# A change to a kernel

A Trainium2 kernel in raw Bass. Each change is traced through the code before it is run; then its result is given, and at the end why.

## The inputs

From the reference program:

~~~python
D_MODEL = 2048
BATCH = 1
SEQ = 256
DEPTH = 1
D_CONV = D_MODEL // 2
CONV_GROUPS = 16
CONV_WIDTH = 3
D_ATTN = D_MODEL - D_CONV
N_HEADS = 8
HEAD_DIM = D_ATTN // N_HEADS
D_MIX = D_CONV + D_ATTN
D_IN = 4 * D_CONV + 4 * D_ATTN
MOBA_BLOCK = 256
MOBA_TOPK = 3
Q_CHUNK = 64
EPS = 1e-6
CTX_LEN = 256
GRID_W = 64
HEAD_DIM_2 = 64
N_Q_HEADS = D_MODEL // (2 * HEAD_DIM_2)
N_KV_HEADS = N_Q_HEADS // 4
ATTN_WIDTH = N_Q_HEADS * HEAD_DIM_2
KV_WIDTH = N_KV_HEADS * HEAD_DIM_2
POOL_WINDOWS = (2, 4, 8, 16)
POOL_GROUPS = len(POOL_WINDOWS)
POOL_WIDTH = D_MODEL - ATTN_WIDTH
POOL_GROUP_DIM = POOL_WIDTH // POOL_GROUPS
MIX_WIDTH = ATTN_WIDTH + POOL_WIDTH
IN_WIDTH = ATTN_WIDTH + 2 * KV_WIDTH + POOL_WIDTH
D_FF = 4 * D_MODEL
WINDOW = 128
BLOCK = 128
ROPE_BASE = 10000.0
N_MOD = 6
NEG_INF = -1e30
_drawn_inputs = setup_inputs
def setup_inputs(seed=0):
    out = dict(first_inputs(seed))
    for name, value in second_inputs(seed + 1).items():
        if name != "x":
            out[name + "_2"] = value
    return out
def setup_inputs(seed=0):
    import zlib
    import numpy as np
    out = dict(_drawn_inputs(seed))
    spreads = {}
    factors = {'ctx_2': 4.045,
     'norm_attn_w_2': 8.0,
     'norm_mlp_w_2': 7.36,
     'attn_sink_2': 8.0,
     'pool_scale_2': 3.065,
     'final_norm_w_2': 2.915}
    for name, (base, spread) in spreads.items():
        noise = np.random.default_rng([zlib.crc32(name.encode()), seed]).standard_normal(out[name].shape)
        drawn = base * np.exp(spread * noise) if base else spread * noise
        out[name] = __import__('jax').numpy.asarray(drawn.astype(out[name].dtype))
    for name, factor in factors.items():
        out[name] = (out[name] * factor).astype(out[name].dtype)
    return out
~~~

## The kernel

This version passes the check below. Parts that the changes do not touch are left out, as marked.

~~~python
from contextlib import ExitStack, contextmanager
import numpy as np
import concourse.bass as bass
from concourse import mybir
ALU = mybir.AluOpType
ACT = mybir.ActivationFunctionType
AX = mybir.AxisListType
F32 = mybir.dt.float32
F32R = mybir.dt.float32r
BF16 = mybir.dt.bfloat16
P = 128
T = 256
D = 2048
KT = D // P
# ... lines 15 to 18 left out
HEADS = 8
CONV_TILES = 8
UNITS_IN, UNITS_OUT = 64, 16
UNITS_KV, UNITS_Q, UNITS_U = 8, 8, 8
MLP_GROUPS = 4
U_OUT1 = UNITS_IN
U_KV = U_OUT1 + UNITS_OUT
U_Q = U_KV + UNITS_KV
U_POOL = U_Q + UNITS_Q
U_OUT2 = U_POOL + UNITS_U
U_MLP = U_OUT2 + UNITS_OUT
UNITS = U_MLP + MLP_GROUPS * 2 * KT
RING = 4
WINDOWS = (2, 4, 8, 16)
PAD = 8
# ... lines 34 to 41 left out
ADA_TILES = 96
SH_A, SC_A, G_A, SH_M, SC_M, G_M = range(0, ADA_TILES, KT)
LAPS = {
    "act heads": {"hi_done": 8, "head": 1, "probs_ready": 1, "v_copied": 1, "p_copied": 1, "sum": 2, "sq_ready": 2, "head_copied": 1, "z_exp": 1},
    "act conv": {"hi_done": 8, "nt": 1, "nt_hi": 1, "x_new": 1, "sum": 1, "sq_ready": 1, "z_exp": 1},
    "act w_out": {"nt": 4, "nt_hi": 4, "sqs": 4, "sq_ready": 4, "hi_done": 8},
    "act q": {"p_turned": 4, "p_copied": 4, "hi_done": 4, "values": 2, "nt_hi": 2, "tile": 2, "es_ready": 2, "probs_ready": 8},
    "act w_out_2": {"sqs": 4, "sq_ready": 4, "hi_done": 8},
# ... lines 50 to 57 stand in the diff
    "dve up": {"seq": 2, "lo_done": 4, "nt": 2, "inB": 2},
    "dve down": {"lo_done": 4},
    "dve last down": {"seq": 2, "lo_done": 4, "sqs": 2, "sq_added": 2},
}
class Turns:
    def __init__(self):
        self.base, self.i, self.per, self.local = {}, None, {}, {}
    def value(self, name, back=0):
# ... lines 66 to 77 left out
    def lap(self, eng, n, name):
        self._close()
        per = LAPS.get(name, {})
        with eng.Fori(0, n) as i:
            self.i, self.per = i, per
            yield i
        assert self.local == per, (name, self.local)
        for name, count in per.items():
            self.base[name] = self.base.get(name, 0) + n * count
        self.i, self.per, self.local = None, {}, {}
def program(nc, t_in, out):
    with ExitStack() as ctx:
        def sb(name, shape, dt=F32):
            return ctx.enter_context(nc.sbuf_tensor(name, shape, dt))
        def sem(name):
            return ctx.enter_context(nc.semaphore(name))
        resid = sb("resid", [P, KT, T])
        actA = sb("actA", [P, KT, 2 * T], F32R)
        actB = sb("actB", [P, KT, 2 * T], F32R)
# ... lines 97 to 99 left out
        ada_raw = sb("ada_raw", [P, 2, 4, 512])
        vec = sb("vec", [P, NVEC])
        adav = sb("adav", [P, 2, ADA_TILES])
        scale_a = sb("scale_a", [P, 2, KT])
        scale_m = sb("scale_m", [P, KT])
        ident = sb("ident", [P, P])
        ones = sb("ones", [P, P])
# ... lines 107 to 112 stand in the diff
        ms = sb("ms", [P, 4])
        rr = sb("rr", [P, 4])
        neg_half = sb("neg_half", [P, 4])
        sqsum = sb("sqsum", [P, T])
        t4 = sb("t4", [P, 4, T])
# ... lines 118 to 123 stand in the diff
        qg, kn, ze = (W[:, i * T:(i + 1) * T] for i in range(4, 7))
        Vt1 = W[:, 1792:2048]
# ... lines 126 to 136 left out
        with nc.sbuf_tensor("x_tok", [P, 2, D], F32) as x_tok, nc.sbuf_tensor("ctx_tok", [P, 2, D], F32) as ctx_tok:
            pass
        with nc.sbuf_tensor("mix1", [P, 4, 8, T], F32) as mix1:
            pass
        y_attn, z_attn, y_conv, z_conv = (mix1[:, i] for i in range(4))
        with nc.sbuf_tensor("actC", [P, KT, 2 * T], F32R) as actC:
            pass
        with nc.sbuf_tensor("blk2", [P, 8192], F32) as blk2:
# ... lines 145 to 157 left out
        ADA = ctx.enter_context(nc.psum_tensor("ADA", [P, 512], F32))
        M = ctx.enter_context(nc.psum_tensor("M", [P, 512], F32))
        S = [ctx.enter_context(nc.psum_tensor(f"S{i}", [P, 512], F32)) for i in range(4)]
# ... lines 161 to 166 stand in the diff
        tok_in, ctxtok_in, resid_in, pool_in, blk2_in = (
            sem(n) for n in ("tok_in", "ctxtok_in", "resid_in", "pool_in", "blk2_in"))
        raw_full = [sem(f"raw_full{i}") for i in range(RING)]
        ada_full = [sem(f"ada_full{i}") for i in range(2)]
        ctx_full = [sem(f"ctx_full{i}") for i in range(4)]
        hi_done = sem("hi_done")
        lo_done = sem("lo_done")
        w_used = sem("w_used")
# ... lines 175 to 180 stand in the diff
        sum_ready = sem("sum_ready")
        sum_taken = sem("sum_taken")
        sq_added = sem("sq_added")
        x_new = sem("x_new")
        c_exp, es_ready = sem("c_exp"), sem("es_ready")
        ms_ready = sem("ms_ready")
        rstd_ready = sem("rstd_ready")
        diag_ready = sem("diag_ready")
        bc_ready = sem("bc_ready")
        nt_ready = sem("nt_ready")
        nt_hi = sem("nt_hi")
        inA, inB, inC = sem("inA"), sem("inB"), sem("inC")
        c_ready, scale_ready = sem("c_ready"), sem("scale_ready")
        const_ready = sem("const_ready")
        scores_ready, negmax_ready, probs_ready, probs_scaled = (sem(n) for n in (
# ... lines 196 to 199 left out
        qk_ready, z_exp, z_used = sem("qk_ready"), sem("z_exp"), sem("z_used")
# ... lines 201 to 206 left out
        block = ctx.enter_context(nc.Block())
        @block.sync
        def _(sp):
            stream, ada_w = t_in["stream"], t_in["w_ada"]
            def weight(slot, n, first=False):
                row = n if isinstance(n, int) else sp.snap(n)
                if not first:
                    free = n - 3 if isinstance(n, int) else sp.snap(n - 3)
# ... lines 215 to 227 stand in the diff
            sp.dma_start(maskb[:], t_in["masks"]).then_inc(small_in, 16)
            sp.dma_start(resid[:], t_in["xT"]).then_inc(resid_in, 16)
# ... lines 230 to 263 stand in the diff
            sp.wait_ge(out_sent, 64)
        def one(i, add=0):
            return slice(i + add, i + add + 1) if isinstance(i, int) else bass.ds(i + add if add else i, 1)
        class At:
            def __init__(self, base, per=0, i=0):
                self.base, self.per, self.i = base, per, i
            def unit(self, j, add=0, times=1):
                v = (self.base + j) * times + add
                return v if isinstance(self.i, int) and not self.i else self.i * (self.per * times) + v
            def loads(self, j, half):
                v = self.base // 2 + 2 + (2 * j + half) // 4
                return v if isinstance(self.i, int) and not self.i else self.i * (self.per // 2) + v
        @block.gpsimd
        def _(pool):
# ... lines 278 to 294 left out
            with pool.Fori(0, 3) as i:
                for s in range(4):
                    pool.wait_ge(inC, i * 4 + s + 1)
                    pool.dma_start(ctx_raw[:, s:s + 1], t_in["ctxT"][:, bass.ds(i * 4 + 4 + s, 1)]).then_inc(ctx_full[s], 16)
            power(13)
            pool.wait_ge(w_used, 2 * U_KV + 8)
            pool.dma_start(inv_count, t_in["inv_count"]).then_inc(blk2_in, 16)
# ... lines 302 to 308 stand in the diff
            power(15)
        @block.tensor
        def _(pe):
            turn = Turns()
            def half_unit(at, j, half, x, ready=None, ready_base=0):
                slot = (2 * j + half) % RING
                pe.wait_ge(lo_done, at.unit(j, 1 + half, 2))
                if half == 0 and not (isinstance(at.i, int) and at.base + j < 2):
                    pe.wait_ge(evac_done, at.unit(j, -1))
                bank = G[j % 2][:, 0:T]
                for n in range(KT // 2):
                    k = half * KT // 2 + n
                    if ready is not None:
                        pe.wait_ge(ready, ready_base + k + 1)
                    cols = slice(n * P, (n + 1) * P)
                    pe.matmul(bank, hi[:, slot, cols], x[:, k, 0:T], start=(k == 0), stop=False, skip_group_check=True)
                    pe.matmul(bank, lo[:, slot, cols], x[:, k, 0:T], start=False, stop=False, skip_group_check=True)
                    m = pe.matmul(bank, hi[:, slot, cols], x[:, k, T:2 * T], start=False, stop=(k == KT - 1),
                                  skip_group_check=True)
                m.then_inc(w_used, 1)
            def unit(at, j, x, ready=None, ready_base=0, ada=None):
                half_unit(at, j, 0, x, ready, ready_base)
                if ada is not None:
                    if ada % KT == 0 and ada > 0:
                        ada_turn()
                    else:
                        ada_rows(ada)
                half_unit(at, j, 1, x, ready, ready_base)
                if ada is not None and ada % KT == 0 and ada > 0:
                    ada_rows(ada)
            def ada_rows(n):
                block, k = divmod(n, KT)
                if n == 0:
# ... lines 342 to 350 stand in the diff
                pe.wait_ge(ada_copied, turn.next("block"))
                for m in range(4):
# ... lines 353 to 358 stand in the diff
                n = turn.next("sum", 1)
                if not (isinstance(n, int) and n == 0):
                    pe.wait_ge(sum_taken, n)
                for c, x in enumerate(tiles):
                    m = pe.matmul(SUMS[:, c:c + 1], x, ones[:, 0:1], start=(c == 0), stop=(c == len(tiles) - 1),
                                  skip_group_check=True)
# ... lines 365 to 368 left out
            def head_scores():
# ... lines 370 to 373 left out
                pe.matmul(S[0][:, T:3 * P], maskb[:, 0], maskb[:, 1], start=False, stop=True,
                          skip_group_check=True).then_inc(scores_ready, 1)
# ... lines 376 to 382 left out
            def head_values():
# ... lines 384 to 386 left out
                pe.matmul(S[3][:, P:T], Vt1[:, P:T], PT1[:, T:3 * P], start=False, stop=True,
                          skip_group_check=True).then_inc(head_ready, 1)
            ss0 = [sq[:, 0, 0:P], sq[:, 0, P:T]]
            ss1 = [sq[:, 1, 0:P], sq[:, 1, P:T]]
# ... lines 391 to 422 stand in the diff
                if tail:
                    broadcast()
# ... lines 425 to 429 left out
                    broadcast(CTX_BC)
            for h in range(CONV_TILES):
# ... lines 432 to 438 stand in the diff
                token_sums(ssum, wait_sq=False)
            def turn_values(y, evacuated, copied):
                pe.wait_ge(evac_done, evacuated)
                pe.wait_ge(v_copied, copied)
                pe.transpose(S[2][:, 0:P], y[:, 0:P], ident[:])
                pe.transpose(S[2][:, P:T], y[:, P:T], ident[:]).then_inc(v_turned, 1)
            def rotate(y, evacuated):
                pe.wait_ge(evac_done, evacuated)
                n = turn.next("rot", 1)
                if not (isinstance(n, int) and n == 0):
# ... lines 449 to 462 stand in the diff
            turn_values(y2[:, 1], U_KV + 4, 9)
            unit(at, 5, actA)
# ... lines 465 to 490 left out
            def tile_values(s):
# ... lines 492 to 495 left out
                pe.wait_ge(rope_done, turn.value("rot"))
                for k in range(4):
                    v = V2 if k < 2 else Vc
                    for h in range(2):
                        g = 128 * s + 64 * h
# ... lines 501 to 507 stand in the diff
                if last:
# ... lines 509 to 517 stand in the diff
                    tile_scores(1 - s)
            turn.base["scaled"] = HEADS
# ... lines 520 to 540 stand in the diff
                if g == 0:
                    pe.wait_ge(pool_in, 16)
                else:
                    pe.wait_ge(inB, KT + 8 + 2 * g)
# ... lines 545 to 568 left out
            for g in range(MLP_GROUPS):
                base = U_MLP + 2 * KT * g
                pair_units(8, base, actA, inA if g == 0 else None, 2 * KT)
# ... lines 572 to 577 stand in the diff
        def _(act):
            turn = Turns()
            def own(event):
                act.wait_ge(event, turn.next(event.name))
            def copy(dst, src):
                return act.activation(dst, src, ACT.Copy)
            def split(at, j, half=1):
                slot = (2 * j + half) % RING
                act.wait_ge(raw_full[slot], at.loads(j, half) * 16)
                act.wait_ge(w_used, at.unit(j, 1 + half, 2))
                copy(hi[:, slot], raw[:, slot]).then_inc(hi_done, 1)
                own(hi_done)
            def evacuated(at, j):
                act.wait_ge(evac_done, at.unit(j, 1))
# ... lines 592 to 597 left out
            def ada_copy(block):
                act.wait_ge(ada_used, (block + 1) * KT)
                copy(adas, ADA[:]).then_inc(ada_copied, 1)
                own(ada_copied)
# ... lines 602 to 710 left out
            act.wait_ge(ctxtok_in, 16)
            for t in range(2):
# ... lines 713 to 729 stand in the diff
            def square(at, j, src):
                n = turn.next("sqs")
                evacuated(at, j)
                act.wait_ge(sq_added, n)
                act.activation(src[0], src[1], ACT.Square).then_inc(sq_ready, 1)
                own(sq_ready)
            def out_body(at, i, ctx_too):
                for j in range(4):
                    u = bass.ds(i * 4 + j, 1)
                    split(at, j, 0)
                    if ctx_too:
# ... lines 741 to 750 stand in the diff
                own(v_copied)
            at = At(U_KV)
# ... lines 753 to 804 left out
            with turn.lap(act, 3, "act q") as i:
                at = At(U_Q + 2, 2, i)
                slot(at, 0, y2[:, 0], True, True, bass.ds(i, 1), roped=i * 2 + 3)
                slot(at, 1, y2[:, 1], True, True, bass.ds(i + 4, 1), roped=i * 2 + 4)
# ... lines 809 to 815 stand in the diff
                for m in range(2):
                    high(actB[:, 8 + 2 * g + m, 0:T], t4[:, m])
# ... lines 818 to 852 left out
        def _(dve):
            turn = Turns()
            turn.base[sq_added.name] = 2
            def own(event):
                dve.wait_ge(event, turn.next(event.name))
            BC3 = BC.rearrange("p (a t) -> p a t", a=1)
            CTX_BC3 = CTX_BC.rearrange("p (a t) -> p a t", a=1)
            def seq(ins):
                ins.then_inc(dve_seq, 1)
                dve.wait_ge(dve_seq, turn.next("seq"))
            def tt(dst, a, b, op):
                return dve.tensor_tensor(dst, a, b, op)
            def split(at, j, half=1):
                slot = (2 * j + half) % RING
                dve.wait_ge(hi_done, at.unit(j, 5 + half, 2))
                tt(lo[:, slot], raw[:, slot], hi[:, slot], ALU.subtract).then_inc(lo_done, 1)
                own(lo_done)
# ... lines 870 to 873 left out
            def evacuated(at, j):
                dve.wait_ge(evac_done, at.unit(j, 1))
            def low(dst_hi, dst_lo, src, done):
                dve.wait_ge(nt_hi, turn.next("nt"))
                tt(dst_lo, src, dst_hi, ALU.subtract).then_inc(done, 1)
                own(done)
# ... lines 880 to 896 left out
            def norm_tiles(first, n, gain, shift, src=resid):
                for k in range(first, first + n):
                    ins = dve.scalar_tensor_tensor(t4[:, k % 4], src[:, k], gain(k), BC, ALU.mult, ALU.mult)
# ... lines 900 to 908 left out
            def col(name, k=0, n=1):
                a = VEC[name]
                return vec[:, a + k:a + k + n] if isinstance(k, int) else vec[:, bass.ds(k + a, n)]
            def silu(dst):
                dve.wait_ge(z_exp, turn.next("z"))
                seq(dve.tensor_scalar(ze, ze, 1.0, None, ALU.add))
# ... lines 915 to 922 stand in the diff
                    ins = tt(adav[:, r, tiles].rearrange("p (m g) -> p m g", m=4), both[:, r],
# ... lines 924 to 929 stand in the diff
                seq(dve.reduce_max(sm[:, 1:2], S[0][:, P:3 * P], AX.X))
                dve.scalar_tensor_tensor(sm[:, 2:4], sm[:, 0:2], -1.0, sm[:, 4:6], ALU.mult, ALU.mult).then_inc(negmax_ready, 1)
                own(negmax_ready)
            def head_scale():
                dve.wait_ge(probs_ready, turn.value("head"))
                seq(dve.reciprocal(sm[:, 8:10], sm[:, 6:8]))
# ... lines 936 to 952 stand in the diff
                dve.wait_ge(sum_taken, turn.value("sum"))
# ... lines 954 to 959 left out
                dve.wait_ge(bc_ready, turn.value("norm"))
                dve.scalar_tensor_tensor(kn, yk, col("k_gain"), BC, ALU.mult, ALU.mult).then_inc(qk_ready, 1)
                own(qk_ready)
                split(at, 3)
# ... lines 964 to 978 stand in the diff
                split(at, 0)
                if i is not None:
# ... lines 981 to 984 left out
                evacuated(at, 1)
                tt(upad[:, 2:2 + T], yk, yq, ALU.mult)
# ... lines 987 to 992 stand in the diff
                seq(dve.scalar_tensor_tensor(qg, upad[:, 1:1 + T], cw[:, 1:2], qg, ALU.mult, ALU.add))
                seq(dve.scalar_tensor_tensor(qg, upad[:, 2:2 + T], cw[:, 2:3], qg, ALU.mult, ALU.add))
                y = y_conv[:, one(j)]
                tt(y, qg.rearrange("p (a t) -> p a t", a=1), yv.rearrange("p (a t) -> p a t", a=1), ALU.mult).then_inc(x_new, 1)
# ... lines 997 to 1001 left out
                if tail:
                    take_sums(ss[:, 4:6], SUMS[:, 0:2])
                    dve.wait_ge(sum_taken, turn.value("sum"))
# ... lines 1005 to 1010 stand in the diff
            dve.wait_ge(small_in, 96)
# ... lines 1012 to 1022 left out
            for r in range(2):
                tt(cpad[:, :, 6 + r], col("c", KT * r, KT), sm[:, KT * r:KT * (r + 1)], ALU.mult).then_inc(c_ready, 1)
                own(c_ready)
            dve.wait_ge(resid_in, 16)
# ... lines 1027 to 1052 stand in the diff
            mean_square(ss[:, 6:8], CONV_TILES * P)
            diagonal(0)
            dve.wait_ge(bc_ready, turn.value("norm"))
            for b in range(4):
                for k in (2 * b, 2 * b + 1):
                    u, m = k % 2, 1 + k % 2
                    seq(dve.scalar_tensor_tensor(t4[:, 3 * u], y_conv[:, k], col("conv_gain", k), BC, ALU.mult, ALU.mult))
                    tt(t4[:, m], t4[:, 3 * u], z_conv[:, k], ALU.mult).then_inc(nt_ready, 1)
                    own(nt_ready)
                for k in (2 * b, 2 * b + 1):
                    low(actB[:, 8 + k, 0:T], actB[:, 8 + k, T:2 * T], t4[:, 1 + k % 2], inB)
            def add_squares(s):
# ... lines 1065 to 1076 stand in the diff
                    dve.tensor_scalar(t4[:, 3:4], t4[:, 2:3], adav[:, 1, u], None,
                                      ALU.add).then_inc(nt_ready, 1)
                    own(nt_ready)
# ... lines 1080 to 1086 stand in the diff
            dve.wait_ge(sum_taken, turn.value("sum"))
            mean_square(ss[:, 8:10], D)
            seq(dve.memset(sqsum[:], 0.0))
            at = At(U_KV)
            def scaled_rope(y, dst, done=None):
# ... lines 1092 to 1095 left out
                dve.wait_ge(rope_done, turn.value("rot"))
                ins = tt(dst, t2a, t2b, ALU.add)
                if done is not None:
                    ins.then_inc(done, 1)
# ... lines 1100 to 1107 stand in the diff
                    dve.wait_ge(bc_ready, turn.value("norm"))
                if n < 4:
# ... lines 1110 to 1131 left out
            def slot(at, s, before, last, sink=None, out_tile=None):
                split(at, s, 0)
                if before:
                    for t in range(2):
                        dve.wait_ge(p_turned, turn.next("p_turned") * 2 + HEADS)
                        dve.tensor_copy(turned[:, 1, :, t * P:(t + 1) * P],
                                        S[2 + t][:].rearrange("p (k t) -> p k t", k=4)).then_inc(p_copied2, 1)
                        own(p_copied2)
                if last:
                    scaled_rope(y2[:, 1 - s], qr, qr_ready)
                    seq(dve.tensor_copy(sm[:, 32:36], sinks[:, sink]))
                if before:
                    low(actB[:, out_tile, 0:T], actB[:, out_tile, T:2 * T], M[:, 0:T].rearrange("p (a t) -> p a t", a=1), inB)
                if last:
                    tile_softmax(1 - s)
                split(at, s)
                if last:
                    tile_scale()
# ... lines 1150 to 1153 left out
            with turn.lap(dve, 3, "dve q") as i:
                at = At(U_Q + 2, 2, i)
                slot(at, 0, True, True, bass.ds(i * 8 + 4, 4), bass.ds(i, 1))
                slot(at, 1, True, True, bass.ds(i * 8 + 8, 4), bass.ds(i + 4, 1))
            at = At(U_POOL)
# ... lines 1159 to 1165 stand in the diff
                if g:
                    dve.wait_ge(pool_ready, g)
                for m in range(2):
                    src, bufs, width, length = upad2[:, m], (wsA, wsB), 1, T + 2 * PAD
                    while width < w:
                        length -= width
                        dst = bufs[0]
                        seq(tt(dst[:, 0:length], src[:, 0:length], src[:, width:width + length], ALU.add))
                        src, bufs, width = dst, bufs[::-1], 2 * width
# ... lines 1175 to 1218 left out
            dve.wait_ge(scale_ready, 3)
            dve.wait_ge(bc_ready, turn.value("norm"))
            for b in range(4):
# ... lines 1222 to 1235 stand in the diff
                    if gate is None:
                        tt(acc[:, u], acc[:, u], summed(at, j), ALU.add).then_inc(evac_done, 1)
                    else:
                        seq(tt(t4[:, 2 + j:3 + j], acc[:, u], summed(at, j), ALU.add))
                        dve.scalar_tensor_tensor(resid[:, u], t4[:, 2 + j:3 + j], gate, resid[:, u], ALU.mult,
                                                 ALU.add).then_inc(evac_done, 1)
                    if splits:
                        split(at, j)
# ... lines 1244 to 1255 stand in the diff
                                 adav[:, 0, bass.ds(i * 2 + G_M + j, 1)])
                    for j in range(2):
# ... lines 1258 to 1316 left out
    up, down = a["w_mlp_up_2"][0], a["w_mlp_down_2"][0]
# ... lines 1318 to 1348 left out
~~~

## The check

Each version is built for the chip and then run in the instruction-level simulator with its race detector on. The run must end, and the outputs must be finite and agree with the reference within bounds. A version can fail by a data race, a semaphore race, a deadlock, NaN or inf, wrong values, a read of memory that it has not written, or a refusal by the build. The simulator fills memory that was never written with NaN and refuses most reads of bytes that still belong to an earlier tile.

## Change 1, to the kernel above

~~~diff
--- before.py
+++ after.py
@@ -50,8 +50,6 @@
     "act up": {"nt_hi": 2, "hi_done": 4},
     "act down": {"hi_done": 4},
     "act last down": {"hi_done": 4, "sqs": 2, "sq_ready": 2},
-    "dve heads": {"head": 1, "seq": 4, "negmax_ready": 1, "lo_done": 8, "probs_scaled": 1, "sum": 2, "sum_taken": 2, "ms_ready": 1, "norm": 1, "diag_ready": 1, "qk_ready": 1, "z": 1},
-    "dve conv": {"seq": 7, "nt_ready": 1, "lo_done": 8, "nt": 1, "inB": 1, "x_new": 1, "z": 1, "sum": 1, "sum_taken": 1},
     "dve w_out": {"seq": 4, "nt_ready": 4, "lo_done": 8, "nt": 4, "inC": 4, "sqs": 4, "sq_added": 4},
     "dve q": {"p_turned": 4, "p_copied2": 4, "rot": 2, "seq": 14, "rope_done": 2, "qr_ready": 2, "nt": 2, "inB": 2, "scores": 8, "negmax_ready": 2, "lo_done": 4, "tile": 2, "probs_scaled": 8},
     "dve w_out_2": {"lo_done": 8, "sqs": 4, "sq_added": 4},
@@ -107,6 +105,7 @@
         sel = sb("sel", [P, 2])
         sel8 = sb("sel8", [P, 8])
         cpad = sb("cpad", [P, KT, 38])
+        part = sb("part", [P, 512])
         maskb = sb("maskb", [P, 4, P], BF16)
         sinks = sb("sinks", [P, 32])
         ss = sb("ss", [P, 12])
@@ -118,6 +117,7 @@
         sq = sb("sq", [P, 2, T])
         sm = sb("sm", [P, 48])
         W = sb("W", [P, 4096])
+        part_m = W[:, 0:2048].rearrange("p (c n) -> p c n", c=4)
         diag, adas = W[:, 3328:3584], W[:, 3584:4096]
         ctx_raw = W[:, 0:1024].rearrange("p (s t) -> p s t", s=4)
         yq, yk, yv, yz = (W[:, i * T:(i + 1) * T] for i in range(4))
@@ -161,6 +161,8 @@
         BC = M[:, 0:T]
         SUMS = S[1][:, 3 * P:3 * P + 4]
         ROT = M[:, T:2 * T]
+        PART = M[:, T:T + 4]
+        PARTS = S[1][:, 0:KT]
         CTX_BC = S[3][:, T:2 * T]
         ORDER = (0, 2, 1, 3)
         small_in = sem("small_in")
@@ -175,6 +177,7 @@
         evac_done = sem("evac_done")
         ada_used = sem("ada_used")
         ada_copied = sem("ada_copied")
+        ada_taken, part_summed, part_added = sem("ada_taken"), sem("part_summed"), sem("part_added")
         ada_summed = sem("ada_summed")
         ada_added = sem("ada_added")
         sq_ready = sem("sq_ready")
@@ -215,13 +218,6 @@
                     sp.wait_ge(lo_done, free)
                 src = stream[row] if isinstance(row, int) else stream[bass.ds(row, 1)].rearrange("a p n -> (a p) n")
                 sp.dma_start(raw[:, slot, :], src).then_inc(raw_full[slot], 16)
-            def ada(n, slot, first=False):
-                row = n if isinstance(n, int) else sp.snap(n)
-                if not first:
-                    free = n - 1 if isinstance(n, int) else sp.snap(n - 1)
-                    sp.wait_ge(ada_used, free)
-                src = ada_w[row] if isinstance(row, int) else ada_w[bass.ds(row, 1)].rearrange("a p n -> (a p) n")
-                sp.dma_start(ada_raw[:, slot].rearrange("p k n -> p (k n)"), src).then_inc(ada_full[slot], 16)
             sp.dma_start(x_tok[:], t_in["x_tok"]).then_inc(tok_in, 16)
             for dst, name in ((vec, "vec"), (ident, "ident"), (ones, "ones"), (sel, "sel"), (sinks, "sinks")):
                 sp.dma_start(dst[:], t_in[name]).then_inc(small_in, 16)
@@ -230,34 +226,44 @@
             for s in range(RING):
                 weight(s, s, first=True)
             sp.dma_start(ctx_tok[:], t_in["ctx_tok"]).then_inc(ctxtok_in, 16)
+            def ada_load(row, slot, event=None, value=0):
+                if event is not None:
+                    sp.wait_ge(event, value if isinstance(value, int) else sp.snap(value))
+                src = ada_w[row] if isinstance(row, int) else ada_w[bass.ds(sp.snap(row), 1)].rearrange("a p n -> (a p) n")
+                sp.dma_start(ada_raw[:, slot].rearrange("p k n -> p (k n)"), src).then_inc(ada_full[slot], 16)
             for n in range(RING, 2 * RING):
                 weight(n % RING, n)
-            ada(0, 0, first=True)
-            ada(1, 1, first=True)
-            with sp.Fori(0, U_KV // 4) as i:
-                for j in range(4):
-                    ada(i * 4 + j + 2, j % 2)
-                    weight(2 * j % RING, i * 8 + 2 * j + 8)
-                    weight((2 * j + 1) % RING, i * 8 + 2 * j + 9)
+            ada_load(0, 0)
+            ada_load(2 * KT, 1)
+            for u in range(U_KV):
+                n = u // 2 + 1
+                if u < U_OUT1 - 2 and u % 2 == 0:
+                    ada_load(n, 0, ada_used, n)
+                elif u < U_OUT1 - 2:
+                    ada_load(2 * KT + n, 1, ada_taken, n)
+                elif u == U_OUT1 - 2:
+                    ada_load(4 * KT, 0, ada_used, 2 * KT)
+                elif u == U_OUT1 - 1:
+                    ada_load(4 * KT + 1, 1, ada_taken, 2 * KT)
+                elif u < U_KV - 2:
+                    e = u - U_OUT1 + 2
+                    ada_load(4 * KT + e, e % 2, ada_used, 2 * KT + e - 1)
+                weight(2 * u % RING, 2 * u + 8)
+                weight((2 * u + 1) % RING, 2 * u + 9)
             with sp.Fori(0, UNITS_KV * 2 // RING) as i:
                 for j in range(RING):
                     weight(j, i * RING + 2 * U_KV + 8 + j)
-            def q_lap(i, more):
-                ada(i * 4 + 82, 0)
-                ada(i * 4 + 83, 1)
-                weight(0, i * 4 + 2 * U_Q + 8)
-                weight(1, i * 4 + 2 * U_Q + 9)
-                if more:
-                    ada(i * 4 + 84, 0)
-                    ada(i * 4 + 85, 1)
-                weight(2, i * 4 + 2 * U_Q + 10)
-                weight(3, i * 4 + 2 * U_Q + 11)
-            with sp.Fori(0, 3) as i:
-                q_lap(i, True)
-            q_lap(3, False)
-            with sp.Fori(0, (2 * UNITS - 2 * U_POOL - 8) // RING) as i:
+            with sp.Fori(0, (2 * U_MLP - 2 * U_Q - 8) // RING) as i:
                 for j in range(RING):
-                    weight(j, i * RING + 2 * U_POOL + 8 + j)
+                    weight(j, i * RING + 2 * U_Q + 8 + j)
+            sp.wait_ge(ada_used, 3 * KT)
+            with sp.Fori(0, KT) as i:
+                ada_load(i + 5 * KT, 1, ada_taken, i + 2 * KT)
+                for j in range(RING):
+                    weight(j, i * RING + 2 * U_MLP + j)
+            with sp.Fori(0, (2 * UNITS - 2 * U_MLP - 4 * KT) // RING) as i:
+                for j in range(RING):
+                    weight(j, i * RING + 2 * U_MLP + 4 * KT + j)
             for i in range(4):
                 sp.wait_ge(out_ready, 4 * i + 4)
                 sp.dma_start(out[:, 4 * i:4 * i + 4, :], resid[:, 4 * i:4 * i + 4, :]).then_inc(out_sent, 16)
@@ -302,7 +308,7 @@
             pool.dma_start(rope, t_in["rope"]).then_inc(blk2_in, 16)
             pool.dma_start(rot, t_in["rot"]).then_inc(blk2_in, 16)
             pool.memset(upad2, 0.0).then_inc(sink_ready, 1)
-            pool.wait_ge(ada_used, 96)
+            pool.wait_ge(ada_used, 3 * KT)
             pool.dma_start(pool_w, t_in["pool_w"]).then_inc(pool_in, 16)
             power(14)
             pool.memset(acc, 0.0).then_inc(acc_zero, 1)
@@ -342,9 +348,10 @@
                     pe.wait_ge(c_ready, 2)
                 elif k == 0:
                     pe.wait_ge(ada_added, block)
-                pe.wait_ge(ada_full[n % 2], 16 * (n // 2 + 1))
+                slot, load = (0, n + 1) if n < 2 * KT else (n % 2, 2 * KT + (n - 2 * KT) // 2 + 1)
+                pe.wait_ge(ada_full[slot], 16 * load)
                 for g in range(4):
-                    m = pe.matmul(ADA[32 * g:32 * g + 32, :], cpad[:, 4 * (k % 4) + g, 6 - 2 * (k // 4):38 - 2 * (k // 4)], ada_raw[:, n % 2, g, :],
+                    m = pe.matmul(ADA[32 * g:32 * g + 32, :], cpad[:, 4 * (k % 4) + g, 6 - 2 * (k // 4):38 - 2 * (k // 4)], ada_raw[:, slot, g, :],
                                   start=(k == 0), stop=(k == KT - 1), tile_position=(0, 32 * g), skip_group_check=True)
                 m.then_inc(ada_used, 1)
             def ada_turn():
@@ -353,6 +360,14 @@
                     x = pe.matmul(ADA[:, 8 * m:8 * m + 8], adas[:, m * P:(m + 1) * P], sel8[:], start=(m == 0), stop=(m == 3),
                                   skip_group_check=True)
                 x.then_inc(ada_summed, 1)
+            def part_sums(n):
+                pe.wait_ge(ada_taken, 4 * (n + 1))
+                if n:
+                    pe.wait_ge(part_added, n)
+                for m in range(4):
+                    x = pe.matmul(PART[:, m:m + 1], part[:, m * P:(m + 1) * P], ones[:, 0:1], start=(m == 0), stop=(m == 3),
+                                  skip_group_check=True)
+                x.then_inc(part_summed, 1)
             def token_sums(tiles, wait_sq=True):
                 if wait_sq:
                     pe.wait_ge(sq_ready, turn.next("sq"))
@@ -391,32 +406,37 @@
             ssum = [sqsum[:, 0:P], sqsum[:, P:T]]
             def head_body(h):
                 at, prev = At(4 * h), h > 0
-                unit(at, 0, actA, None if prev else inA, ada=4 * h)
+                unit(at, 0, actA, None if prev else inA, ada=2 * h)
                 if prev:
                     head_scores()
-                unit(at, 1, actA, ada=4 * h + 1)
+                if prev and h % 2 == 0:
+                    part_sums(h // 2 - 1)
+                unit(at, 1, actA)
                 if prev:
                     head_turn()
-                unit(at, 2, actA, ada=4 * h + 2)
+                unit(at, 2, actA, ada=2 * h + 1)
                 if prev:
                     head_values()
                 token_sums(ss0 + ss1)
-                unit(at, 3, actA, ada=4 * h + 3)
+                unit(at, 3, actA)
                 broadcast()
                 if prev:
                     token_sums(ss0)
             def conv_body(h):
                 at, tail = At(4 * h), h == HEADS
-                unit(at, 0, actA, ada=4 * h)
+                unit(at, 0, actA, ada=2 * h)
                 if tail:
                     head_scores()
-                unit(at, 1, actA, ada=4 * h + 1)
+                unit(at, 1, actA)
+                if h % 2 == 0:
+                    pe.wait_ge(inB, h - HEADS)
+                    part_sums(h // 2 - 1)
                 if tail:
                     head_turn()
-                unit(at, 2, actA, ada=4 * h + 2)
+                unit(at, 2, actA, ada=2 * h + 1)
                 if tail:
                     head_values()
-                unit(at, 3, actA, ada=4 * h + 3)
+                unit(at, 3, actA)
                 if tail:
                     token_sums(ss0)
                 token_sums(ss1)
@@ -432,7 +452,9 @@
                 conv_body(HEADS + h)
             broadcast()
             for n in range(UNITS_OUT):
-                unit(At(U_OUT1), n, actB, inB, ada=U_OUT1 + n)
+                unit(At(U_OUT1), n, actB, inB, ada=2 * KT + n)
+                if n == 1:
+                    part_sums(7)
             def total_sums(n):
                 pe.wait_ge(sq_added, 2 + 16 * n)
                 turn.base["sq"] = turn.value("sq") + 16
@@ -449,14 +471,13 @@
                     pe.wait_ge(rope_done, n)
                 pe.matmul(ROT, rot, y, start=True, stop=True, skip_group_check=True).then_inc(rot_ready, 1)
             at = At(U_KV)
-            half_unit(at, 0, 0, actC, inC)
-            ada_turn()
-            half_unit(at, 0, 1, actC, inC)
+            unit(at, 0, actC, inC)
             total_sums(1)
             half_unit(at, 1, 0, actC)
             broadcast()
             half_unit(at, 1, 1, actC)
             unit(at, 2, actC)
+            ada_turn()
             unit(at, 3, actC)
             turn_values(y2[:, 0], U_KV + 3, 8)
             unit(at, 4, actA, inA, KT)
@@ -501,7 +522,7 @@
                         m = pe.matmul(M[64 * h:64 * h + 64, 0:T], v[:, k % 2, g:g + 64], turned[:, h, k, :],
                                       start=(k == 0), stop=(k == 3), tile_position=(0, 64 * h), skip_group_check=True)
                 m.then_inc(head_ready, 1)
-            def slot(at, s, before, last, ada=None):
+            def slot(at, s, before, last):
                 unit(at, s, actA)
                 if before:
                     tile_turn()
@@ -509,9 +530,6 @@
                     if before:
                         pe.wait_ge(inB, turn.value("values") + KT)
                     rotate(y2[:, 1 - s], at.unit(s))
-                if ada is not None:
-                    ada_rows(ada)
-                    ada_rows(ada + 1)
                 if before:
                     tile_values(s)
                 if last:
@@ -520,21 +538,16 @@
             at = At(U_Q)
             unit(at, 0, actA)
             turn_values(y2[:, 1], U_KV + 8, 11)
-            ada_rows(5 * KT)
-            ada_rows(5 * KT + 1)
             unit(at, 1, actA)
             rotate(y2[:, 0], U_Q + 1)
-            ada_rows(5 * KT + 2)
-            ada_rows(5 * KT + 3)
             pe.wait_ge(v_copied, 12)
             tile_scores(0)
             for n in range(2, UNITS_Q, 2):
                 at = At(U_Q + n)
-                slot(at, 0, True, True, ada=5 * KT + 2 * n)
-                slot(at, 1, True, True, ada=5 * KT + 2 * n + 2)
+                slot(at, 0, True, True)
+                slot(at, 1, True, True)
             at = At(U_POOL)
             slot(at, 0, True, True)
-            ada_turn()
             slot(at, 1, True, False)
             def mix(g):
                 pe.wait_ge(pooled_ready, g + 1)
@@ -572,6 +585,12 @@
                 unit(At(base + KT), 0, actB, inB, KT * (2 + g))
                 unit(At(base + KT), 1, actB)
                 pair_units(7, base + KT + 2, actB)
+                if g == 0:
+                    pe.wait_ge(ada_taken, 3 * KT)
+                    for k in range(KT):
+                        x = pe.matmul(PARTS[:, k:k + 1], part_m[:, k // 4, k % 4 * P:(k % 4 + 1) * P], ones[:, 0:1],
+                                      start=(k == 0), stop=(k == KT - 1), skip_group_check=True)
+                    x.then_inc(part_summed, 1)
             total_sums(3)
             broadcast()
         @block.scalar
@@ -713,17 +732,12 @@
                 act.activation(W[:, 0:D], ctx_tok[:, t], ACT.Square, accum_out=ss[:, 2 + t:3 + t]).then_inc(act_seq, 1)
                 act.wait_ge(act_seq, turn.next("seq"))
             head_body(At(0), None)
-            with turn.lap(act, 3, "act heads") as i:
+            with turn.lap(act, 7, "act heads") as i:
                 head_body(At(4, 4, i), y_attn[:, bass.ds(i, 1)])
-            head_body(At(16), y_attn[:, 3:4], 0)
-            with turn.lap(act, 3, "act heads") as i:
-                head_body(At(20, 4, i), y_attn[:, bass.ds(i + 4, 1)])
-            conv_body(At(32), True, None, 1)
-            with turn.lap(act, 3, "act conv") as i:
+            conv_body(At(32), True, None, 0)
+            with turn.lap(act, 7, "act conv") as i:
                 conv_body(At(36, 4, i), False, i)
-            conv_body(At(48), False, 3, 2)
-            with turn.lap(act, 3, "act conv") as i:
-                conv_body(At(52, 4, i), False, i + 4)
+            ada_copy(1)
             high(actB[:, 7, 0:T], t4[:, 1])
             for k in range(8):
                 high(actB[:, 8 + k, 0:T], t4[:, 1 + k % 2])
@@ -741,10 +755,9 @@
                         high(actC[:, u, 0:T], t4[:, 3:4])
                     square(at, j, (sq[:, j % 2:j % 2 + 1], resid[:, u]))
                     split(at, j)
-            ada_copy(3)
             with turn.lap(act, 4, "act w_out") as i:
                 out_body(At(U_OUT1, 4, i), i, True)
-            ada_copy(4)
+            ada_copy(2)
             def value_copy(dst, count):
                 act.wait_ge(v_turned, count)
                 copy(dst, S[2][:, 0:T].rearrange("p (t n) -> p t n", t=2)).then_inc(v_copied, 1)
@@ -809,7 +822,6 @@
             at = At(U_POOL)
             inner = slice(PAD, PAD + T)
             act.wait_ge(sink_ready, 1)
-            ada_copy(5)
             slot(at, 0, upad2[:, 0, inner], True, True, slice(3, 4))
             slot(at, 1, upad2[:, 1, inner], True, False, slice(7, 8))
             def pool_high(g):
@@ -915,8 +927,8 @@
                 seq(dve.reciprocal(ze, ze))
                 tt(dst, yz.rearrange("p (a t) -> p a t", a=1), ze.rearrange("p (a t) -> p a t", a=1),
                    ALU.mult).then_inc(z_used, 1)
-            def ada_add(block):
-                dve.wait_ge(ada_summed, block + 1)
+            def ada_add(n, block):
+                dve.wait_ge(ada_summed, n + 1)
                 both = ADA[:, 0:32].rearrange("p (g m r) -> p r m g", m=4, r=2)
                 tiles = slice(block * KT, (block + 1) * KT)
                 for r in range(2):
@@ -924,6 +936,27 @@
                              col("b_ada", block * KT, KT).rearrange("p (m g) -> p m g", m=4), ALU.add)
                 ins.then_inc(ada_added, 1)
                 own(ada_added)
+            def ada_take(dst, load):
+                dve.wait_ge(ada_full[1], 16 * load)
+                k = (load - 1) % 4 * 4
+                for m in range(4):
+                    w, c = ada_raw[:, 1, m, :], cpad[:, k + m, 6:7]
+                    if k + m == 0:
+                        seq(dve.tensor_scalar(dst, w, c, None, ALU.mult))
+                    elif m < 3:
+                        seq(dve.scalar_tensor_tensor(dst, w, c, dst, ALU.mult, ALU.add))
+                    else:
+                        dve.scalar_tensor_tensor(dst, w, c, dst, ALU.mult, ALU.add).then_inc(ada_taken, 1)
+                        own(ada_taken)
+            def part_take(n):
+                if n % 4 == 0 and n:
+                    dve.wait_ge(part_summed, n // 4)
+                ada_take(part[:], n + 1)
+            def part_add(n):
+                dve.wait_ge(part_summed, n + 1)
+                at = 2 * KT + 4 * n
+                tt(adav[:, 0, at:at + 4], PART, col("b_ada", at, 4), ALU.add).then_inc(part_added, 1)
+                own(part_added)
             def head_max():
                 dve.wait_ge(scores_ready, turn.next("head"))
                 dve.reduce_max(sm[:, 0:1], S[0][:, 0:P], AX.X)
@@ -936,17 +969,19 @@
                 dve.tensor_scalar(P1[:, 0:P], P1[:, 0:P], sm[:, 8:9], None, ALU.mult)
                 dve.tensor_scalar(P1[:, P:3 * P], P1[:, P:3 * P], sm[:, 9:10], None, ALU.mult).then_inc(probs_scaled, 1)
                 own(probs_scaled)
-            def head_body(at, prev, h, block=None):
+            def head_body(n):
+                at, prev, h = At(4 * n), n > 0, slice(n, n + 1)
                 split(at, 0, 0)
-                if block is not None:
-                    ada_add(block)
                 if prev:
                     head_max()
                 split(at, 0)
                 if prev:
                     head_scale()
                 split(at, 1, 0)
+                part_take(2 * n)
                 split(at, 1)
+                if prev and n % 2 == 0:
+                    part_add(n // 2 - 1)
                 split(at, 2, 0)
                 take_sums(sm[:, 36:40], SUMS, add=False)
                 split(at, 2)
@@ -964,15 +999,17 @@
                 silu(z_attn[:, h])
                 if prev:
                     take_sums(ss[:, 4:6], SUMS[:, 0:2])
+                part_take(2 * n + 1)
             def attn_tile(i, i_read):
                 seq(dve.scalar_tensor_tensor(t4[:, 0:1], y_attn[:, i_read], col("attn_gain", i), BC3, ALU.mult, ALU.mult))
                 tt(t4[:, 1:2], t4[:, 0:1], z_attn[:, i_read], ALU.mult).then_inc(nt_ready, 1)
                 own(nt_ready)
-            def conv_body(at, tail, j, i, block=None):
+            def conv_body(j):
+                at, tail, i = At(4 * HEADS + 4 * j), j == 0, j - 1 if j else None
+                n = HEADS + j
                 split(at, 0, 0)
-                if block is not None:
-                    ada_add(block)
                 if tail:
+                    ada_add(0, 0)
                     head_max()
                 if i is not None:
                     attn_tile(i, one(i))
@@ -987,6 +1024,9 @@
                 w = VEC["conv_w"]
                 seq(dve.tensor_copy(cw, vec[:, w + 3 * j:w + 3 * j + 3] if isinstance(j, int) else vec[:, bass.ds(j * 3 + w, 3)]))
                 split(at, 1)
+                part_take(2 * n)
+                if n % 2 == 0:
+                    part_add(n // 2 - 1)
                 split(at, 2, 0)
                 evacuated(at, 2)
                 seq(dve.tensor_scalar(qg, upad[:, 0:T], cw[:, 0:1], None, ALU.mult))
@@ -1005,6 +1045,7 @@
                     mean_square(ss[:, 4:6], HEADS * HD1)
                     diagonal(0)
                 take_sums(ss[:, 6:8], SUMS[:, 0:2])
+                part_take(2 * n + 1)
                 if tail:
                     dve.wait_ge(bc_ready, turn.value("norm"))
             dve.wait_ge(const_ready, 5)
@@ -1027,26 +1068,14 @@
             dve.wait_ge(bc_ready, 1)
             for b in range(4):
                 norm_tiles(4 * b, 4, lambda k: col("gain1", k), None)
-            head_body(At(0), False, slice(0, 1))
+            head_body(0)
             dve.wait_ge(act_seq, 4)
             mean_square(ss[:, 2:4], D)
             diagonal(0)
-            with turn.lap(dve, 3, "dve heads") as i:
-                head_body(At(4, 4, i), True, bass.ds(i + 1, 1))
-            head_body(At(16), True, slice(4, 5), 0)
-            with turn.lap(dve, 3, "dve heads") as i:
-                head_body(At(20, 4, i), True, bass.ds(i + 5, 1))
-            conv_body(At(32), True, 0, None, 1)
-            for r in range(2):
-                dve.scalar_tensor_tensor(scale_a[:, r], adav[:, r, SC_A:SC_A + KT], 1.0, col("norm_attn", 0, KT), ALU.add,
-                                         ALU.mult).then_inc(scale_ready, 1)
-                own(scale_ready)
-            with turn.lap(dve, 3, "dve conv") as i:
-                conv_body(At(36, 4, i), False, i + 1, i)
-            conv_body(At(48), False, 4, 3, 2)
-            with turn.lap(dve, 3, "dve conv") as i:
-                conv_body(At(52, 4, i), False, i + 5, i + 4)
-            dve.wait_ge(scale_ready, 2)
+            for n in range(1, HEADS):
+                head_body(n)
+            for n in range(CONV_TILES):
+                conv_body(n)
             attn_tile(7, slice(7, 8))
             low(actB[:, 7:8, 0:T], actB[:, 7:8, T:2 * T], t4[:, 1:2], inB)
             dve.wait_ge(sum_taken, turn.value("sum"))
@@ -1065,12 +1094,20 @@
                 dve.wait_ge(sq_ready, turn.next("sqs") + 2 * HEADS + CONV_TILES)
                 tt(sqsum[:], sqsum[:], sq[:, s], ALU.add).then_inc(sq_added, 1)
                 own(sq_added)
-            def out_lap(at, i, block=None):
+            def modulation_ready():
+                ada_add(1, 1)
+                for r in range(2):
+                    dve.scalar_tensor_tensor(scale_a[:, r], adav[:, r, SC_A:SC_A + KT], 1.0, col("norm_attn", 0, KT), ALU.add,
+                                             ALU.mult).then_inc(scale_ready, 1)
+                    own(scale_ready)
+            def out_lap(at, i, first=False):
                 for j in range(4):
                     u = bass.ds(i * 4 + j, 1) if not isinstance(i, int) else slice(i * 4 + j, i * 4 + j + 1)
                     split(at, j, 0)
-                    if j == 0 and block is not None:
-                        ada_add(block)
+                    if j == 0 and first:
+                        modulation_ready()
+                    if j == 2 and first:
+                        part_add(7)
                     tt(resid[:, u], resid[:, u], summed(at, j), ALU.add).then_inc(evac_done, 1)
                     dve.wait_ge(ctx_full[j], i * 16 + 16)
                     seq(dve.scalar_tensor_tensor(t4[:, 2:3], ctx_raw[:, j:j + 1], scale_a[:, 1, u], CTX_BC3, ALU.mult, ALU.mult))
@@ -1080,7 +1117,7 @@
                     split(at, j)
                     low(actC[:, u, 0:T], actC[:, u, T:2 * T], t4[:, 3:4], inC)
                     add_squares(j % 2)
-            out_lap(At(U_OUT1), 0, 3)
+            out_lap(At(U_OUT1), 0, True)
             with turn.lap(dve, 3, "dve w_out") as i:
                 out_lap(At(U_OUT1 + 4, 4, i), i + 1)
             take_sums(ss[:, 8:10], SUMS[:, 0:2], add=False)
@@ -1100,8 +1137,8 @@
                     own(done)
             for n in range(UNITS_KV):
                 split(at, n, 0)
-                if n == 0:
-                    ada_add(4)
+                if n == 4:
+                    ada_add(2, 4)
                 split(at, n)
                 if n == 0:
                     diagonal(0)
@@ -1159,7 +1196,6 @@
             inner = slice(PAD, PAD + T)
             dve.wait_ge(sink_ready, 1)
             slot(at, 0, True, True, slice(28, 32), slice(3, 4))
-            ada_add(5)
             slot(at, 1, True, False, None, slice(7, 8))
             def window(g):
                 w = WINDOWS[g]
@@ -1222,14 +1258,12 @@
                 norm_tiles(4 * b, 4, lambda k: scale_m[:, k:k + 1], lambda k: adav[:, 0, SH_M + k:SH_M + k + 1])
             for g in range(MLP_GROUPS):
                 base = U_MLP + 2 * KT * g
-                with turn.lap(dve, 8, "dve up") as i:
-                    for j in range(2):
-                        at, u = At(base, 2, i), bass.ds(i * 2 + j, 1)
-                        split(at, j, 0)
-                        evacuated(at, j)
-                        seq(tt(t4[:, 2 + j], t4[:, j], t4[:, j], ALU.mult))
-                        split(at, j)
-                        low(actB[:, u, 0:T], actB[:, u, T:2 * T], t4[:, 2 + j:3 + j], inB)
+                def up(at, j, u):
+                    split(at, j, 0)
+                    evacuated(at, j)
+                    seq(tt(t4[:, 2 + j], t4[:, j], t4[:, j], ALU.mult))
+                    split(at, j)
+                    low(actB[:, u, 0:T], actB[:, u, T:2 * T], t4[:, 2 + j:3 + j], inB)
                 def down(at, j, u, splits, gate):
                     if splits:
                         split(at, j, 0)
@@ -1244,12 +1278,27 @@
                     if gate is not None:
                         add_squares(j)
                 if g == 0:
+                    for n in range(KT):
+                        up(At(base + n // 2 * 2), n % 2, slice(n, n + 1))
+                        if n % 2 == 1:
+                            ada_take(part_m[:, n // 8], 2 * KT + KT // 2 + n // 2 + 1)
                     dve.wait_ge(acc_zero, 1)
-                if g < MLP_GROUPS - 1:
+                    for n in range(KT):
+                        down(At(base + KT + n // 2 * 2), n % 2, slice(n, n + 1), True, None)
+                        if n % 2 == 1:
+                            ada_take(part_m[:, 2 + n // 8], 2 * KT + KT // 2 + KT // 2 + n // 2 + 1)
+                else:
+                    with turn.lap(dve, 8, "dve up") as i:
+                        for j in range(2):
+                            up(At(base, 2, i), j, bass.ds(i * 2 + j, 1))
+                if g == 1:
+                    dve.wait_ge(part_summed, 9)
+                    seq(tt(adav[:, 0, G_M:G_M + KT], PARTS, col("b_ada", G_M, KT), ALU.add))
+                if 0 < g < MLP_GROUPS - 1:
                     with turn.lap(dve, 8, "dve down") as i:
                         for j in range(2):
                             down(At(base + KT, 2, i), j, bass.ds(i * 2 + j, 1), True, None)
-                else:
+                elif g:
                     with turn.lap(dve, 7, "dve last down") as i:
                         for j in range(2):
                             down(At(base + KT, 2, i), j, bass.ds(i * 2 + j, 1), True,
~~~

### Trace

1. The hunks, in order.
- LAPS: drops "dve heads" and "dve conv".
- SBUF: new `part` [P,512] (2 KiB per partition) and `part_m` on W[:, 0:2048].
- PSUM: `PART` = M[:, T:T+4], `PARTS` = S[1][:, 0:KT].
- Semaphores: new `ada_taken`, `part_summed`, `part_added`.
- SP: `ada` becomes `ada_load`. There is an 80-step unrolled loop, then weight loops, then a 16-trip loop mixing ada rows 80..95 with weights from 2*U_MLP.
- Pool: waits ada_used 48 instead of 96.
- PE: new slot/load numbering in `ada_rows`, new `part_sums`, thinner ada in heads and convs, renumbered ada rows in w_out, `ada_turn` moved in KV, ada rows dropped from q, and a 16-column sum after MLP group 0.
- ACT: 7-trip laps, `ada_copy` blocks 0, 1, 2.
- DVE: new `ada_take`, `part_take`, `part_add`, unrolled heads and convs, `modulation_ready`, `ada_add` (n, block), MLP group 0 unrolled with `ada_take`, and the G_M add in group 1.

2. Numbers: U_OUT1=64, U_KV=80, U_Q=88, U_POOL=96, U_OUT2=104, U_MLP=120, UNITS=248. Weights are counted in halves, half-unit 2u+half.
- PE `half_unit` waits lo_done 2u+1+half.
- DVE `split` waits hi_done `at.unit(j, 5 + half, 2)` = 2u+5+half, so at unit u it handles half index 2u+4+half, two units ahead.
- ACT `split` waits `raw_full[slot]` for `at.loads`, the same index.

3. ada_full[0]: row 0 is load 1. For even u from 0 to 60, rows 1..31 are loads 2..32, and row 64 at u=62 is load 33. PE uses (0, n+1) for n<32, and n=32 gives slot 0, load 32+0+1=33. On slot 1, row 32 is load 1, rows 33..63 are loads 2..32, and row 65 is load 33. PE n=33 gives slot 1, load 33. The counts agree. For u=64..77, row 64+e waits ada_used 32+e-1, which is exactly the use of row 64+e-2 in the same slot. No overwrite.

4. Is the arithmetic of `ada_take` right? PE row k multiplies contraction tiles 4*(k%4)+g into column quarter k//4. `ada_take` uses `k = (load - 1) % 4 * 4` and `cpad[:, k + m, 6:7]`, so it walks the same tiles over four loads. Four loads make one quarter, `part_sums` turns four slices into four columns, and `part_add(n)` stores at 32+4n. The old rearrange gives index quarter*4+slice, the same place. Closed.

5. Can `part` be overwritten while PE reads it? `part_take` with n%4==0 waits part_summed n//4. Head h=2: PE `part_sums(0)` waits ada_taken 4, meaning takes 0..3 (heads 0 and 1), and DVE `part_take(4)` waits part_summed 1. Conv h=14: `part_sums(6)` waits 28, `part_take(28)` waits 7. The last, `part_sums(7)`, waits 32. Closed.

6. PART shares bank M with BC, and the Trainium skill's PSUM page makes simultaneous access by two engines to one bank and quadrant an error. In heads, ada_taken 2h comes from the last take of head h-1, after its BC reads. In convs, PE also waits inB h-8, reached after `attn_tile(j-1)`. The next `attn_tile` follows `part_add`, which waits part_summed. In w_out, unit 0 has waited inB 16, past the conv norm reads. The `low` that raises inB in conv stands in left-out lines after `split(at, 0)`, so its place before `part_take` is not proved by print. Nothing printed contradicts it.

7. Does SP block itself in the unrolled loop? At step u it waits, then issues weights 2u+8 and 2u+9, which the splits at unit u+2 need.
- u=1 waits ada_taken 1: DVE `part_take(0)` follows `split(at, 1, 0)`, half 6, loaded before the loop.
- u=3 waits ada_taken 2 at the end of head 0. The last split there is half 11, issued at u=1.
- u=31 waits 16 at the end of head 7 (unit 31), needing half 67, issued at u=29.
- u=63 waits 32 at the end of conv 15, needing half 131, issued at u=61.

Each wait is met at unit u by work that needs only steps up to u-2. Closed.

8. ada turns: ACT copies 0, 1, 2 wait ada_used 16, 32, 48. PE turns stand at unit 32, at unit 64, and after KV unit 2. DVE adds wait ada_summed 1, 2, 3, and `ada_rows(16)` and `ada_rows(32)` wait ada_added 1 and 2. These match. Whether a left-out buffer reuses adas between KV unit 0 and unit 3 is not printed.

9. Weight loops: u ends at half 167, KV gives 168..183, then (240-176-8)/4=14 trips give 184..239. The mixed loop gives `weight(j, i * RING + 2 * U_MLP + j)`: i=0 is 240..243, i=1 is 244..247, i=15 is 300..303. The last loop has (496-240-64)/4=48 trips, 304..495. Coverage is complete.

10. Does the mixed loop keep the two-unit lead of step 7? Its first line is `ada_load(i + 5 * KT, 1, ada_taken, i + 2 * KT)`. Trip 0 waits ada_taken 32, already met, loads row 80 and issues weights 240..243. Trip 1 waits ada_taken 33 before weight 244. The 33rd increment can only come from DVE `ada_take(part_m[:, n // 8], 2 * KT + KT // 2 + n // 2 + 1)` at n=1, load 41. That stands after `up(At(120), 0, ...)` and `up(At(120), 1, ...)`.

11. `up` at n=0 opens with `split(at, j, 0)`: wait hi_done 240+5=245, half index 244. ACT raises that only after `raw_full[0]` reaches at.loads(0,0)=120//2+2=62 loads, and the 62nd load of slot 0 is half 4*61=244. So DVE waits for ACT, ACT waits for weight 244, SP holds weight 244 until ada_taken 33, and ada_taken 33 lies behind DVE's own wait. That is a cycle.

12. Could another count break it? `ada_taken` is incremented only in `ada_take`, and the calls before MLP are part_take 0..31, exactly 32. hi_done rises once per half. The SP queue takes its waits in program order, and no other engine issues weight 244. In step 7 the wait at unit u gates weights for u+2. Here the wait met at unit 121 gates a weight consumed at unit 120. The cycle holds on every schedule.

13. Remaining places: ada_full[1] has 32+8=40 loads before row 80, so loads 41..56 match DVE. PE waits ada_taken 48 and DVE waits part_summed 9, both consistent by count. PARTS is written after the older S[1] sums are consumed. None of these is reached.

14. The earlier phases show no printed fault in counts, banks or data. The first certain failure is at the start of MLP group 0: SP at trip 1, ACT on raw_full[0], DVE on hi_done 245, with PE starving soon after. The forecast is a deadlock. The residual doubt lies in left-out lines.

Verdict before the run: it deadlocks (chance of passing: 3 in 100).

### Result

The version deadlocked.

~~~text
DeadlockException: Deadlock detected!
simulate(): machine quiescent with 7 timeline(s) still parked — deadlock:
  Core 0: DVE waits for ACT, ACT waits for SP, SP waits for DVE.
  The program has branches, so an instruction said to be still to come may never run.
  Core 0: DVE is stuck at I-14071 (TensorTensor, kernel.py:876): hi_done (Sem116) is 244 and must be >= 245. ACT I-10677 (Activation, kernel.py:602) would add 1, but comes 1 instruction after I-15187, where ACT is stuck; 31 more instructions would add to it.
  Core 0: ACT is stuck at I-15187 (FusedRegOps, just before kernel.py:602): raw_full0 (Sem106) is 976 and must be >= 992. SP I-672 (DMACopy, kernel.py:220) adds 16 on each pass of its loop, and SP is stuck in that loop at I-15110; 1 more instruction would add to it.
  Core 0: SP is stuck at I-15110 (FusedRegOps, just before kernel.py:233): ada_taken (Sem122) is 32 and must be >= 33. DVE I-14101 (TensorScalarPtr, kernel.py:949) would add 1, but comes 19 instructions after I-14071, where DVE is stuck; 15 more instructions would add to it.
  Core 0: PE is stuck at I-15130 (FusedRegOps, just before kernel.py:330): lo_done (Sem117) is 244 and must be >= 245. DVE I-14071 (TensorTensor, kernel.py:876) would add 1, but DVE is stuck at it; 87 more instructions would add to it.
  Core 0: PL is stuck at I-846 (TensorTensor, kernel.py:295): ms_ready (Sem134) is 14 and must be >= 15. DVE I-15044 (TensorScalarPtr, kernel.py:899) would add 1, but comes 452 instructions after I-14071, where DVE is stuck.
~~~

## Trying a fix

Steps 10 to 12 name this cycle: hi_done 244 of 245, raw_full0 976 of 992 and ada_taken 32 of 33 are its three waits. The load's wait precedes weights that the awaited take needs; each trip must issue its four weights before that wait.

~~~diff
--- before.py
+++ after.py
@@ -259,7 +259,7 @@
             sp.wait_ge(ada_used, 3 * KT)
             with sp.Fori(0, KT) as i:
-                ada_load(i + 5 * KT, 1, ada_taken, i + 2 * KT)
                 for j in range(RING):
                     weight(j, i * RING + 2 * U_MLP + j)
+                ada_load(i + 5 * KT, 1, ada_taken, i + 2 * KT)
             with sp.Fori(0, (2 * UNITS - 2 * U_MLP - 4 * KT) // RING) as i:
                 for j in range(RING):
~~~

Take 32+i needs halves through 243+4*i, exactly those issued before its wait in trip i; trip 0's wait is already met. The last trip waits for 47 after half 303. Load counts and slots stay unchanged. The remaining risk is a hidden fault in MLP group 0 or later: `part_m` on W, `PARTS` in S[1], or the unrolled up and down calls, whose neighbours are partly left out. Chance of passing: 82 in 100.

The patched version passed the check.

The pass confirms steps 10 to 12 and, in the simulator, the later phases; the patched version was not run on a chip. It cures the fault. From trip 1 the ada load is held by no stricter condition, since its `ada_taken` wait implies the weights' `lo_done` waits; row 80 alone now also stands behind `lo_done` waits that its own wait does not imply. "each trip must" is too strong, and "Take 32+i needs" fails at i=0: trip 0's wait is met, and take 32 needs half 131.

## Why change 1 failed

The deciding rule comes from the code: each queue takes its waits in program order, so no load may stand behind a wait whose release itself needs that load. A wait that the load's consumer releases is safe where no item issued after that wait is needed, directly or through other engines, before the consumer releases it, as in step 7. Before the change, ada rows ended in `q_lap`, and the loop from `U_POOL` issued weights only. A chip would hang too (not run); the Trainium skill's page on debugging hangs names an unsatisfiable set of semaphore waits as a usual cause.

The trace in hindsight. The forecast of a deadlock was right, by the real cause, and steps 10 to 12 decided it; they hold.

Step 6 left the place of `low` in conv open, and step 8 left open the reuse of `adas`; both rested on left-out lines. Step 13's claim that PARTS follows the older S[1] sums was asserted without a quoted line. The patched version touches none of these places and passes, which settles them for the simulator's check only. No second fault showed.

To carry over. When a load queue that prefetches ahead is given a new wait on its consumer, compare every item issued after that wait with the items needed, directly or through other engines, before the awaited increment. Do this again wherever the loop's start index or trip count changes, since here the lead held in the first phase and was lost in the last.
